# A change to a kernel

A Trainium2 kernel in Tile for eight cores. Each change is traced through the code before it is run; then its result is given, and at the end why.

## The inputs

From the reference program:

~~~python
D_MODEL = 1024
BATCH = 1
SEQ = 512
DEPTH = 2
CHUNK = 64
Q_BLOCK = 128
P_DIM = 256
MLA_HEADS = 8
MLA_NOPE = 64
MLA_ROPE = 32
MLA_V = 64
Q_LORA = 256
KV_LORA = 256
ROPE_BASE = 10000.0
SB_HEADS = 8
SB_DIM = 64
FOX_HEADS = 16
FOX_DIM = 64
D_FF = ((-(-8 * D_MODEL // 3)) + 255) // 256 * 256
DEEPNORM_ALPHA = (2.0 * DEPTH) ** 0.25
DEEPNORM_BETA = (8.0 * DEPTH) ** -0.25
N_EVEN = (DEPTH + 1) // 2
N_ODD = DEPTH // 2
IN_A = Q_LORA + KV_LORA + MLA_ROPE
IN_B = 3 * SB_HEADS * SB_DIM
IN_C = 3 * FOX_HEADS * FOX_DIM + FOX_HEADS
MIX_A = MLA_HEADS * MLA_V + SB_HEADS * SB_DIM
MIX_C = FOX_HEADS * FOX_DIM
kernel_name = "hybrid_mla_stickbreak_fox_deepnorm"
_drawn_inputs = setup_float32
def setup_float32(seed: int = 0) -> dict:
    key = jax.random.key(0)
    ks = iter(jax.random.split(key, 32))
    def dense(shape, fan_in, scale=1.0):
        return jax.random.normal(next(ks), shape, jnp.float32) * (fan_in ** -0.5) * scale
    def gain(shape):
        return 1.0 + 0.02 * jax.random.normal(next(ks), shape, jnp.float32)
    def bias(shape):
        return 0.02 * jax.random.normal(next(ks), shape, jnp.float32)
    return {
        "x": jax.random.normal(next(ks), (BATCH, SEQ, D_MODEL), jnp.float32),
        "p": jax.random.normal(next(ks), (DEPTH, BATCH, SEQ, P_DIM), jnp.float32),
        "a_w_in": dense((N_EVEN, D_MODEL, IN_A + IN_B), D_MODEL),
        "a_q_norm": gain((N_EVEN, Q_LORA)),
        "a_w_uq": dense((N_EVEN, Q_LORA, MLA_HEADS * (MLA_NOPE + MLA_ROPE)), Q_LORA),
        "a_kv_norm": gain((N_EVEN, KV_LORA)),
        "a_w_ukv": dense((N_EVEN, KV_LORA, MLA_HEADS * (MLA_NOPE + MLA_V)), KV_LORA),
        "a_w_out": dense((N_EVEN, MIX_A, D_MODEL), MIX_A, DEEPNORM_BETA),
        "c_w_in": dense((N_ODD, D_MODEL, IN_C), D_MODEL),
        "c_b_f": jax.random.uniform(next(ks), (N_ODD, FOX_HEADS), jnp.float32, 1.0, 4.0),
        "c_w_out": dense((N_ODD, MIX_C, D_MODEL), MIX_C, DEEPNORM_BETA),
        "ffn_w1": dense((DEPTH, D_MODEL, D_FF), D_MODEL),
        "ffn_w3": dense((DEPTH, D_MODEL, D_FF), D_MODEL),
        "ffn_w2": dense((DEPTH, D_FF, D_MODEL), D_FF, DEEPNORM_BETA),
        "ln1_g": gain((DEPTH, D_MODEL)),
        "ln1_b": bias((DEPTH, D_MODEL)),
        "ln2_g": gain((DEPTH, D_MODEL)),
        "ln2_b": bias((DEPTH, D_MODEL)),
        "ple_w_proj": dense((DEPTH, P_DIM, D_MODEL), P_DIM),
        "ple_w_gate": dense((DEPTH, D_MODEL, D_MODEL), D_MODEL),
        "ple_b_gate": bias((DEPTH, D_MODEL)),
    }
def setup_float32(seed=0):
    import zlib
    import numpy as np
    out = dict(_drawn_inputs(seed))
    spreads = {}
    factors = {'a_q_norm': 8.0, 'a_kv_norm': 8.0, 'ple_b_gate': 8.0}
    for name, (base, spread) in spreads.items():
        noise = np.random.default_rng([zlib.crc32(name.encode()), seed]).standard_normal(out[name].shape)
        drawn = base * np.exp(spread * noise) if base else spread * noise
        out[name] = __import__('jax').numpy.asarray(drawn.astype(out[name].dtype))
    for name, factor in factors.items():
        out[name] = (out[name] * factor).astype(out[name].dtype)
    return out
def setup_inputs():
    return {k: jnp.asarray(v).astype(jnp.bfloat16) for k, v in setup_float32(0).items()}
~~~

## The kernel

This version passes the check below. Parts that the changes do not touch are left out, as marked.

~~~python
import numpy as np
from concourse import mybir
import concourse.bass as bass
from concourse.kernels.custom_comms.mesh import tile_mesh_allgather_device, tile_mesh_alltoall_device
BF = mybir.dt.bfloat16
F32 = mybir.dt.float32
FP = mybir.dt.float16
AF = mybir.ActivationFunctionType
ALU = mybir.AluOpType
AX = mybir.AxisListType
SYNC = mybir.DependencyInfo(mybir.DependencyClass.Sync, mybir.DependencyReason.DATA)
RG = [list(range(8))]
ALL = ("core_a", "core_b", "hbm")
ALPHA = float(4.0 ** 0.25)
NEG = -1.0e30
def input_shard_spec():
    return {
        "a_w_uq": (None, None, ALL),
        "a_w_ukv": (None, None, ALL),
        "ffn_w1": (None, None, ALL),
        "ffn_w3": (None, None, ALL),
        "ffn_w2": (None, ALL, None),
    }
# ... lines 24 to 58 left out
    qrt = np.concatenate([c, c, s, s], axis=1).T
    return bfc, krt, np.ascontiguousarray(qrt).astype(np.float32)
BNAMES = ["ident", "negtri", "negones", "m_mla", "m_cau", "m_sbT", "m_01", "e4", "sel0", "sel1", "ah", "al", "tri", "gm", "misc"]
def kernel(tc, ins, outs):
    nc = tc.nc
    out = outs[0]
    pe, act, dve, pool = nc.tensor, nc.scalar, nc.vector, nc.gpsimd
    bfc, krt, qrt = _tables()
    import ml_dtypes
    d_id = nc.inline_tensor(np.ascontiguousarray(bfc[:, 0:128]).astype(ml_dtypes.bfloat16), name="c_id")
    d_bfc = nc.inline_tensor(np.ascontiguousarray(bfc[:, 128:]).astype(ml_dtypes.bfloat16), name="c_bf")
    d_krt = nc.inline_tensor(krt, name="c_krt")
    d_qrt = nc.inline_tensor(qrt, name="c_qrt")
    pid = nc.partition_id()
    with tc.sbuf_pool(name="sb", bufs=1) as sb, tc.psum_pool(name="ps", bufs=1) as ps:
        def T(shape, dt, name, tag=None, bufs=1):
            return sb.tile(shape, dt, name=name, tag=tag or name, bufs=bufs)
        EV = {}
        def PT(name, tag="S", shape=(128, 512), dt=F32):
            return ps.tile(list(shape), dt, name=name, tag=tag, bufs={"S": 3, "T": 2, "A": 3}[tag])
        def after(d, ev):
            if ev is not None:
                tc.add_manual_dep(d.ins, ev.ins.name, SYNC, reason="paced load")
        def ld(o, i, ev=None):
            d = nc.sync.dma_start(out=o, in_=i)
            after(d, ev)
            return d
        mk = T([1, 1], F32, "mk")
        def mark():
            return tc.keep_in_program_order(pool.memset(mk[:], 0.0))
        ci = T([128, 128], BF, "ci")
        cb = T([128, 128 * (len(BNAMES) - 1)], BF, "cb")
        C = {n: cb[:, (i - 1) * 128:i * 128] for i, n in enumerate(BNAMES)}
        C["ident"] = ci[:]
        idh = T([128, 128], FP, "idh")
        krs = T([64, 64], F32, "krs")
        qrs = T([128, 512], F32, "qrs")
        x_own = T([64, 1024], BF, "x_own")
# ... lines 97 to 100 left out
        wc = T([128, 8, 544], BF, "wc")
# ... lines 102 to 106 left out
        xoT = T([128, 8, 64], BF, "xoT")
        xsend = T([128, 2, 8, 32], BF, "xsend")
        xall0 = [T([128, 8, 8, 32], BF, "xin%d" % h, tag="xall%d" % h) for h in range(2)]
        tp = PT("tp_xo", "T", (128, 1024), BF)
        for k in range(8):
            pe.transpose(tp[:, k * 64:(k + 1) * 64], x_own[:, k * 128:(k + 1) * 128], C["ident"][0:64, 0:64])
        EV["xs"] = dve.tensor_copy(xsend[:].rearrange("p h k t -> p k h t"), tp[:, 0:512].rearrange("p (k h t) -> p k h t", k=8, h=2))
        dve.tensor_copy(xoT[:].rearrange("p k t -> p (k t)"), tp[:, 0:512])
        for h in range(2):
            tile_mesh_allgather_device(tc, xall0[h][:].rearrange("p r k t -> p r (k t)"), xsend[:, h].rearrange("p k t -> p (k t)"),
                                       "R p f -> S p R f", replica_groups=RG, stream="AB"[h])
        wsb = T([128, 8, 3, 64], BF, "wsb")
        for j in range(3):
            ld(wsb[:, :, j, :], ins["a_w_in"][0][:, bass.ds(pid * 64 + 544 + 512 * j, 64)].rearrange("(k p) n -> p k n", p=128), EV["xs"])
        ld(cb[:], d_bfc[:, :], EV["xs"])
        uq = T([128, 2, 96], BF, "uq")
        ukv = T([128, 2, 128], BF, "ukv")
        gq = T([128, 2, 2], BF, "gq")
        ld(gq[:, 0, :], ins["a_q_norm"][0].rearrange("(f p) -> p f", p=128), EV["xs"])
        ld(gq[:, 1, :], ins["a_kv_norm"][0].rearrange("(f p) -> p f", p=128), EV["xs"])
        ld(uq[:], ins["a_w_uq"][0].rearrange("(f p) n -> p f n", p=128), EV["xs"])
        ld(ukv[:], ins["a_w_ukv"][0].rearrange("(f p) n -> p f n", p=128), EV["xs"])
        wout, gate, proj, w1, w3, w2 = {}, {}, {}, {}, {}, {}
        vec4 = T([4, 5, 2, 256], BF, "vec4")
        p_own = T([128, 256], BF, "p_own")
# ... lines 132 to 134 left out
        nhalf = T([128, 1], F32, "nhalf")
# ... lines 136 to 146 left out
        def p_wout(l):
            wout[l] = t = T([128, 8, 1024], BF, "wout%d" % l, tag="wout")
            if l == 0:
                v = ins["a_w_out"][0].rearrange("(j r p) n -> j p r n", j=2, p=64)
                return [(t[j * 64:(j + 1) * 64, q * 4:q * 4 + 4, :], v[j][:, q * 4:q * 4 + 4, :]) for q in range(2) for j in range(2)]
            v = ins["c_w_out"][0].rearrange("(k p) n -> p k n", p=128)
            return [(t[:, q:q + 2, :], v[:, q:q + 2, :]) for q in range(0, 8, 2)]
        def p_big(dst, key, name, src, tag, nk=8, step=2):
# ... lines 155 to 157 left out
        def p_w13(l):
            r = []
            for d, n in ((w1, "w1"), (w3, "w3")):
                d[l] = t = T([128, 8, 352], BF, "%s_%d" % (n, l), tag=n)
                v = ins["ffn_" + n][l].rearrange("(k p) n -> p k n", p=128)
                r += [(t[:, q * 4:q * 4 + 4, :], v[:, q * 4:q * 4 + 4, :]) for q in range(2)]
            return r
# ... lines 165 to 168 left out
        def p_vec():
            return [(vec4[:, j, :, :], ins[n].rearrange("l (g f) -> g l f", g=4))
                    for j, n in enumerate(["ln1_g", "ln1_b", "ln2_g", "ln2_b", "ple_b_gate"])]
# ... lines 172 to 180 left out
        def fetch(ev, *lists):
            for l in lists:
                for o, i in l:
                    ld(o, i, ev)
        pool.tensor_copy(idh[:], C["ident"])
        pool.tensor_scalar(out=aid[:], in0=C["ident"], scalar1=ALPHA, scalar2=None, op0=ALU.mult)
        uqs = T([128, 2, 128], FP, "uqs")
        ukvs = T([128, 2, 128], FP, "ukvs")
        gqf = T([128, 2, 2], F32, "gqf")
        def prep_small():
            dve.tensor_copy(gqf[:], gq[:])
            for f in range(2):
                dve.tensor_scalar(out=uqs[:, f, 0:96], in0=uq[:, f, :], scalar1=gqf[:, 0, f:f + 1], scalar2=float(96.0 ** -0.5), op0=ALU.mult, op1=ALU.mult)
                dve.tensor_scalar(out=uqs[:, f, 96:112], in0=uqs[:, f, 80:96], scalar1=-1.0, scalar2=None, op0=ALU.mult)
                dve.tensor_copy(uqs[:, f, 112:128], uqs[:, f, 64:80])
                dve.tensor_scalar(out=ukvs[:, f, :], in0=ukv[:, f, :], scalar1=gqf[:, 1, f:f + 1], scalar2=None, op0=ALU.mult)
            dve.tensor_copy(tri[:], C["tri"])
            dve.tensor_copy(gmat[:], C["gm"])
            dve.tensor_copy(nmask[:], C["misc"][:, 0:1])
        cps = PT("cps", "A")
        for k in range(8):
            st, sp_ = (k == 0), (k == 7)
            pe.matmul(cps[0:64, 0:256], xoT[:, k, :], wc[:, k, 0:256], start=st, stop=sp_, skip_group_check=True)
            pe.matmul(cps[64:128, 0:256], xoT[:, k, :], wc[:, k, 256:512], start=st, stop=sp_, skip_group_check=True)
        kps_ = PT("krps", "A")
        for k in range(8):
            pe.matmul(kps_[0:64, 0:32], xoT[:, k, :], wc[:, k, 512:544], start=(k == 0), stop=(k == 7))
        junk = T([128, 256], BF, "junk", bufs=2)
        ss = T([128, 1], F32, "ss")
        act.activation(junk[:], cps[:, 0:256], AF.Square, scale=1.0 / 16, accum_out=ss[:])
        msq = T([128, 1], F32, "msq")
        dve.tensor_scalar(out=msq[:], in0=ss[:], scalar1=1e-6, scalar2=None, op0=ALU.add)
        rr = T([128, 1], F32, "rr")
        pool.tensor_tensor(out=rr[:], in0=msq[:], in1=nhalf[:], op=ALU.pow)
        krt_ = T([64, 128], FP, "krtile")
        pool.memset(krt_[:, 0:64], 0.0)
        ka = T([64, 32], F32, "ka")
        kb_ = T([64, 32], F32, "kb_")
        dve.tensor_tensor(out=ka[:], in0=kps_[0:64, 0:32], in1=krs[:, 0:32], op=ALU.mult)
        dve.tensor_tensor(out=kb_[:, 0:16], in0=kps_[0:64, 16:32], in1=krs[:, 32:48], op=ALU.mult)
        dve.tensor_tensor(out=kb_[:, 16:32], in0=kps_[0:64, 0:16], in1=krs[:, 48:64], op=ALU.mult)
        dve.tensor_tensor(out=krt_[:, 64:96], in0=ka[:], in1=kb_[:], op=ALU.add)
        dve.tensor_tensor(out=krt_[:, 96:128], in0=ka[:], in1=kb_[:], op=ALU.add)
        cn = T([128, 256], FP, "cn")
        dve.tensor_scalar(out=cn[:], in0=cps[:, 0:256], scalar1=rr[:, 0:1], scalar2=None, op0=ALU.mult)
        tp = PT("tp_c", "T", (128, 1024), FP)
        for f in range(2):
            pe.transpose(tp[:, f * 128:(f + 1) * 128], cn[:, f * 128:(f + 1) * 128], idh[:])
        pe.transpose(tp[:, 256:320], krt_[:], idh[0:64, 0:64])
        cT = T([128, 320], FP, "cT")
        ev_c = dve.tensor_copy(cT[:], tp[:, 0:320])
        cTa = T([128, 8, 320], FP, "cTa")
        tile_mesh_allgather_device(tc, cTa[:], cT[:], "R p f -> S p R f", replica_groups=RG, stream="A")
        EV["c"] = ev_c
        prep_small()
        qTs, kTs = T([64, 512], BF, "qTs"), T([64, 512], BF, "kTs")
        vs = T([128, 4, 64], BF, "vs")
        qTm, kTm = T([128, 512], FP, "qTm"), T([128, 512], FP, "kTm")
        vm = T([128, 4, 64], FP, "vm")
        qTf, kTf = T([128, 512], BF, "qTf"), T([128, 512], BF, "kTf")
        vf = T([128, 4, 128], BF, "vf")
        sp4 = T([128, 4, 4], F32, "sp4")
        spc = T([128, 3, 4], F32, "spc")
        a4 = T([4, 512], BF, "a4")
        sbsp = {}
        vb = T([128, 5, 2, 256], F32, "vb")
        def prep_vectors():
            for j in range(4):
                t = PT("vps%d" % j, "A")
                pe.matmul(t[:], C["e4"][0:4, :], vec4[:, j].rearrange("p l f -> p (l f)"), start=True, stop=True)
                (act.copy if j % 2 else dve.tensor_copy)(vb[:, j].rearrange("p l f -> p (l f)"), t[:])
        pT = T([128, 2, 128], BF, "pT")
        phalf = {}
        def prep_p():
            tp = PT("tp_p", "T", (128, 1024), BF)
            for f in range(2):
                pe.transpose(tp[:, f * 128:(f + 1) * 128], p_own[:, f * 128:(f + 1) * 128], C["ident"])
            dve.tensor_copy(pT[:].rearrange("p f t -> p (f t)"), tp[:, 0:256])
            for l in range(2):
                for h in range(2):
                    t = PT("pp%d%d" % (l, h), "A")
                    i = l * 2 + h
                    for f in range(2):
                        for g in range(4):
                            pe.matmul(t[g * 32:(g + 1) * 32, 0:256], pT[:, f, i * 32:(i + 1) * 32], proj[l][:, f, g * 256:(g + 1) * 256],
                                      start=(f == 0), stop=(f == 1), tile_position=(0, g * 32), skip_group_check=True)
                    d = T([128, 256], F32, "ph%d%d" % (l, h))
                    act.activation(d[:], t[:, 0:256], AF.Copy, scale=0.5)
                    phalf[l, h] = d
        def sb_qkv(h):
            hs = slice(h * 256, (h + 1) * 256)
            xa = xall0[h]
            qk = PT("sbqk", "S")
            for k in range(8):
                pe.matmul(qk[:, 0:256].rearrange("p (r t) -> p r t", r=8), wsb[:, k, 0:2, :].rearrange("p j n -> p (j n)"), xa[:, :, k, :], start=(k == 0), stop=(k == 7))
            act.activation(qTs[:, hs], qk[0:64, 0:256], AF.Copy, scale=0.125)
            dve.tensor_copy(kTs[:, hs], qk[64:128, 0:256])
            v = PT("sbv", "S")
            for b in range(2):
                for k in range(8):
                    for r in range(4):
                        pe.matmul(v[r * 32:(r + 1) * 32, b * 64:(b + 1) * 64], xa[:, b * 4 + r, k, :], wsb[:, k, 2, :],
                                  start=(k == 0 and b == 0), stop=(k == 7), tile_position=(0, r * 32), skip_group_check=True)
            dve.tensor_copy(vs[:, h * 2:h * 2 + 2, :].rearrange("p b n -> p (b n)"), v[:, 0:128])
        def sb_softplus(h):
            Z = {}
            nkb = h * 2 + 2
            for pr in range(nkb // 2):
                z = PT("sbz%d" % pr, "SA"[h])
                for j in range(2):
                    kb = pr * 2 + j
                    c0 = 128 if kb == h * 2 + 1 else 0
                    Z[kb] = (z, j * 256, c0)
                    pe.matmul(z[:, j * 256 + c0:(j + 1) * 256], kTs[:, kb * 128:(kb + 1) * 128], qTs[:, h * 256 + c0:(h + 1) * 256],
                              start=(j == 0), stop=False, skip_group_check=True)
            sp = T([128, nkb, 256], BF, "sbsp%d" % h)
            for kb in range(nkb):
                z, o, c0 = Z[kb]
                act.activation(sp[:, kb, c0:256], z[:, o + c0:o + 256], AF.Softplus)
                if kb >= h * 2:
                    dve.tensor_tensor(out=sp[:, kb, c0:c0 + 128], in0=sp[:, kb, c0:c0 + 128], in1=C["m_01"], op=ALU.mult)
            sbsp[h] = (sp, Z, nkb)
        def sb_exp(h):
            sp, Z, nkb = sbsp[h]
            A = T([128, nkb, 256], BF, "sba%d" % h)
            for kb in range(nkb - 1, -1, -1):
# ... lines 307 to 317 left out
                else:
                    act.activation(A[:, o:o + 2, :].rearrange("p k t -> p (k t)"), z[:, 0:512], AF.Exp)
            sbsp[h] = (A, Z, nkb)
        def sb_pv(h, O):
            A, Z, nkb = sbsp[h]
            for kb in range(nkb):
                c0 = Z[kb][2]
                pe.matmul(O[64:128, c0:256], vs[:, kb, :], A[:, kb, c0:256], start=(kb == 0), stop=(kb == nkb - 1), skip_group_check=True)
        def mla_qkv(h):
            hs = slice(h * 256, (h + 1) * 256)
            def cr(f, j):
                o = f * 128 + j * 64 + h * 32
                return cTa[:, :, o:o + 32]
            qp = PT("mq", "S")
            for f in range(2):
                pe.matmul(qp[:, 0:256].rearrange("p (r t) -> p r t", r=8), uqs[:, f, :], cr(f, 0), start=(f == 0), stop=(f == 1))
            act.copy(qTm[0:64, hs], qp[0:64, 0:256])
# ... lines 335 to 347 left out
        def softmax_block(h, b, q_ap, k_ap, mask, aug, v_of, O, o0, nm):
            Q = h * 2 + b
            n = (Q + 1) * 128
            S = PT("S" + nm, "S")
            pe.matmul(S[:, 0:n], q_ap, k_ap(n), start=True, stop=False, skip_group_check=True)
            if aug is not None:
                pe.matmul(S[:, 0:n], aug, a4[:, 0:n], start=False, stop=False, skip_group_check=True)
# ... lines 355 to 358 left out
            P = T([128, 512], dt_, "P", bufs=4)
            act.activation(P[:, 0:n], S[:, 0:n], AF.Exp, bias=st[:, 1:2], accum_out=st[:, 2:3])
            dve.reciprocal(st[:, 3:4], st[:, 2:3])
            dve.tensor_scalar(out=P[:, 0:n], in0=P[:, 0:n], scalar1=st[:, 3:4], scalar2=None, op0=ALU.mult)
            tp = PT("tp_P", "T", (128, 1024), dt_)
            for kb in range(Q + 1):
                pe.transpose(tp[:, kb * 128:(kb + 1) * 128], P[:, kb * 128:(kb + 1) * 128], id_)
            Pt = T([128, 512], dt_, "Pt", bufs=4)
            if b == 0:
                dve.tensor_copy(Pt[:, 0:n], tp[:, 0:n])
            else:
                act.copy(Pt[:, 0:n], tp[:, 0:n])
            for kb in range(Q + 1):
                pe.matmul(O[o0:o0 + 64, b * 128:(b + 1) * 128], v_of(kb), Pt[:, kb * 128:(kb + 1) * 128],
                          start=(kb == 0), stop=(kb == Q), skip_group_check=True)
        xw = {}
        def exch_o(h, l, O):
            s = T([128, 256], BF, "osend%d" % h)
            EV["o", h, l] = dve.tensor_copy(s[:], O[:, 0:256])
            r = T([128, 8, 32], BF, "orecv%d_%d" % (h, l))
            tile_mesh_alltoall_device(tc, r[:], s[:].rearrange("p (s t) -> p s t", s=8), replica_groups=RG, stream="AB"[h])
            return r
        def layer_norm(Y, l, which, h):
            st6 = T([128, 6], F32, "st6", bufs=2)
            dve.bn_stats(st6[:], Y[:, 0:256])
            st2 = T([128, 2], F32, "st2", bufs=2)
            dve.bn_aggr(st2[:], st6[:])
            dve.scalar_tensor_tensor(out=st2[:, 1:2], in0=st2[:, 0:1], scalar=st2[:, 0:1], in1=st2[:, 1:2], op0=ALU.mult, op1=ALU.add)
            pe.matmul(Y[:, 256:258], gmat[:], st2[:], start=False, stop=True, skip_group_check=True)
            ms = T([128, 4], F32, "ms", bufs=2)
            dve.tensor_copy(ms[:, 0:2], Y[:, 256:258])
            dve.scalar_tensor_tensor(out=ms[:, 2:3], in0=ms[:, 0:1], scalar=ms[:, 0:1], in1=ms[:, 1:2], op0=ALU.mult, op1=ALU.subtract, reverse1=True)
# ... lines 391 to 393 left out
            dve.scalar_tensor_tensor(out=t[:], in0=Y[:, 0:256], scalar=ms[:, 0:1], in1=vb[:, which * 2, l, :], op0=ALU.subtract, op1=ALU.mult)
            xb = T([128, 256], BF, "xb", bufs=2)
            dve.scalar_tensor_tensor(out=xb[:], in0=t[:], scalar=rs[:, 0:1], in1=vb[:, which * 2 + 1, l, :], op0=ALU.mult, op1=ALU.add)
            def full():
                x = T([128, 256], F32, "xres%d" % h, bufs=2)
                dve.scalar_tensor_tensor(out=x[:], in0=t[:], scalar=rs[:, 0:1], in1=vb[:, which * 2 + 1, l, :], op0=ALU.mult, op1=ALU.add)
                return x
            return xb, full
        def to_featmajor(xb, h, nm):
            tp = PT("tp_" + nm, "T", (128, 1024), BF)
            for c in range(2):
                pe.transpose(tp[:, c * 128:(c + 1) * 128], xb[:, c * 128:(c + 1) * 128], C["ident"])
            s = T([128, 2, 4, 32], BF, "fm%d" % h, bufs=2)
            EV["x", h] = dve.tensor_copy(s[:].rearrange("p c g t -> p (c g t)"), tp[:, 0:256])
            return s
        def gather_fm(s, h):
            r = T([128, 8, 2, 4, 32], BF, "xall%d" % h, bufs=1)
            tile_mesh_allgather_device(tc, r[:].rearrange("p r c g t -> p r (c g t)"), s[:].rearrange("p c g t -> p (c g t)"),
                                       "R p f -> S p R f", replica_groups=RG, stream="AB"[h])
            return r
        def out_proj(h, l, r, xres):
            Y = PT("Y", "A")
# ... lines 416 to 428 left out
        def ffn(h, l, xa):
            u = T([128, 3, 256], BF, "u%d" % h)
            for m in range(3):
                M = 128 if m < 2 else 96
                ab = PT("ab", "S")
                for j, w in enumerate((w1[l], w3[l])):
                    for kc in range(8):
                        g, c = kc // 2, kc % 2
# ... lines 437 to 442 left out
                dve.scalar_tensor_tensor(out=u[0:M, m, :], in0=v[0:M, :], scalar=0.5, in1=ab[0:M, 256:512], op0=ALU.mult, op1=ALU.mult)
            s = T([128, 8, 8, 32], BF, "fsend%d" % h)
            for bp in range(4):
                f2 = PT("f2", "S")
                for m in range(3):
                    M = 128 if m < 2 else 96
                    for j in range(2):
# ... lines 450 to 459 left out
            tile_mesh_alltoall_device(tc, r[:].rearrange("p r b t -> p r (b t)"), s[:].rearrange("p s b t -> p s (b t)"), replica_groups=RG, stream="AB"[h])
            return r
        def ffn_sum(h, r, xres):
            Y = PT("Y2", "A")
# ... lines 464 to 471 left out
        def ple(h, l, x2, fm):
# ... lines 473 to 481 left out
            dve.scalar_tensor_tensor(out=th[:], in0=th[:], scalar=1.0, in1=phalf[l, h][:], op0=ALU.add, op1=ALU.mult)
            xb = T([128, 256], BF, "xb", bufs=2)
            dve.tensor_tensor(out=xb[:], in0=th[:], in1=x2[:], op=ALU.add)
            def full():
                x3 = T([128, 256], F32, "xres%d" % h, bufs=2)
                dve.tensor_tensor(out=x3[:], in0=th[:], in1=x2[:], op=ALU.add)
                return x3
            return xb, full
        def fox_qkv(h, xa):
# ... lines 491 to 496 left out
                    pe.matmul(qk[:, j * 256:(j + 1) * 256].rearrange("p (r t) -> p r t", r=8), wfx[:, kc, j * 128:(j + 1) * 128], rh(kc), start=(kc == 0), stop=(kc == 7), skip_group_check=True)
            act.activation(qTf[:, hs], qk[:, 0:256], AF.Copy, scale=0.125)
            dve.tensor_copy(kTf[:, hs], qk[:, 256:512])
            v = PT("fv", "S")
            for b in range(2):
                pe.matmul(v[:, b * 130:b * 130 + 130], onesrow[:], bfb[:], start=True, stop=False, skip_group_check=True)
                for kc in range(8):
# ... lines 504 to 510 left out
            for b in range(2):
                Q = h * 2 + b
                if Q == 0:
                    dve.tensor_copy(spc[:, 0, :], sp4[:, 0, :])
                elif Q < 3:
                    dve.tensor_tensor(out=spc[:, Q, :], in0=spc[:, Q - 1, :], in1=sp4[:, Q, :], op=ALU.add)
            c4 = PT("c4", "A")
            for b in range(2):
                Q = h * 2 + b
                if Q:
                    pe.matmul(c4[0:4, b * 128:(b + 1) * 128], spc[:, Q - 1, :], ones32[:], start=(b == 0), stop=False, skip_group_check=True)
                pe.matmul(c4[0:4, b * 128:(b + 1) * 128], sp4[:, Q, :], tri[:], start=(Q == 0), stop=True, skip_group_check=True)
            hi = T([4, 256], BF, "hi4", bufs=2)
            dve.tensor_copy(hi[:], c4[0:4, 0:256])
            dve.scalar_tensor_tensor(out=a4[:, hs], in0=hi[:], scalar=nmask[0:4, :], in1=c4[0:4, 0:256], op0=ALU.mult, op1=ALU.add)
        def half_prog(h):
            sb_qkv(h)
            sb_softplus(h)
            yield
            sb_exp(h)
            mla_qkv(h)
            O = PT("O", "A")
            for b in range(2):
                Q = h * 2 + b
                softmax_block(h, b, qTm[:, Q * 128:(Q + 1) * 128], lambda n: kTm[:, 0:n], C["m_mla"], None, lambda kb: vm[:, kb, :], O, 0, "m")
            sb_pv(h, O)
            r = exch_o(h, 0, O)
            loads("o0", h)
            xres = None
            for l in range(2):
                yield
                Y = out_proj(h, l, r, xres)
                xb, full = layer_norm(Y, l, 0, h)
                xa = gather_fm(to_featmajor(xb, h, "x1"), h)
                x1 = full()
                loads("x1_%d" % l, h)
                yield
                fr = ffn(h, l, xa)
                loads("f%d" % l, h)
                yield
                Y = ffn_sum(h, fr, x1)
                xb, full = layer_norm(Y, l, 1, h)
                fm = to_featmajor(xb, h, "x2")
                x2 = full()
                xb, full = ple(h, l, x2, fm)
                if l == 0:
                    xa = gather_fm(to_featmajor(xb, h, "x3"), h)
                    xres = full()
                    loads("x3", h)
                    yield
                    fox_qkv(h, xa)
                    O = PT("O", "A")
                    for hd in range(2):
                        for b in range(2):
                            Q = h * 2 + b
                            softmax_block(h, b, qTf[hd * 64:(hd + 1) * 64, Q * 128:(Q + 1) * 128], lambda n, hd=hd: kTf[hd * 64:(hd + 1) * 64, 0:n],
                                          C["m_cau"], C["sel%d" % hd][0:4, :], lambda kb, hd=hd: vf[:, kb, hd * 64:(hd + 1) * 64], O, hd * 64, "f")
                    r = exch_o(h, 1, O)
                    loads("o1", h)
            fin = T([128, 8, 256], BF, "xall%d" % h, bufs=1)
            tile_mesh_allgather_device(tc, fin[:], xb[:], "R p f -> S p R f", replica_groups=RG, stream="AB"[h])
            for g in range(4):
                (nc.sync if g % 2 else act).dma_start(out=out[0, h * 256:(h + 1) * 256, g * 256:(g + 1) * 256].rearrange("(r t) f -> t r f", r=8), in_=fin[g * 32:(g + 1) * 32])
        pend = {}
        def loads(stage, h):
# ... lines 576 to 585 left out
                fetch(EV["x", 1], w[:2])
            elif key == ("f0", 0):
                fetch(EV["f", 0], pend["wout1"][2:])
                prep_p()
            elif key == ("f0", 1):
                w = pend["w13"] = p_w13(1)
                fetch(EV["f", 1], w[:2])
# ... lines 593 to 598 left out
                fetch(EV["o", 0, 1], pend["gate1"][:2])
            elif key == ("o1", 1):
                fetch(EV["o", 1, 1], pend["gate1"][2:])
        A_, B_ = half_prog(0), half_prog(1)
        def step(g):
            try:
                next(g)
                return True
            except StopIteration:
                return False
        fetch(EV["c"], [(qrs[64:128, :], d_qrt[:, :])], p_wout(0), p_vec(), p_w13(0))
        step(A_)
        step(B_)
        step(A_)
        prep_vectors()
        la = lb = True
        while la or lb:
            lb = step(B_)
            la = step(A_)
~~~

## The check

Each version is built for the chip and then run in the instruction-level simulator with its race detector on. The run must end, and the outputs must be finite and agree with the reference within bounds. A version can fail by a data race, a semaphore race, a deadlock, NaN or inf, wrong values, a read of memory that it has not written, or a refusal by the build. The simulator fills memory that was never written with NaN and refuses most reads of bytes that still belong to an earlier tile. Tile gives a tile its slot at its first write; tiles of one tag take their slots in the order in which the code first writes them, while other ready work may be reordered; a deadlock over slots is found when the kernel is built.

## Change 1, to the kernel above

~~~diff
--- before.py
+++ after.py
@@ -59,10 +59,56 @@
     qrt = np.concatenate([c, c, s, s], axis=1).T
     return bfc, krt, np.ascontiguousarray(qrt).astype(np.float32)
 BNAMES = ["ident", "negtri", "negones", "m_mla", "m_cau", "m_sbT", "m_01", "e4", "sel0", "sel1", "ah", "al", "tri", "gm", "misc"]
+class PEW:
+    def __init__(self, eng):
+        self.eng, self.t = eng, 0.0
+    def _cost(self, o, rhs, mul):
+        n = 1
+        for d in o.shape[1:]:
+            n *= d
+        c = max(n / 2400.0, 0.027) + 0.002
+        if rhs.dtype == F32:
+            c *= 4
+        self.t += c * mul
+    def matmul(self, o, l, r, **kw):
+        m = o.shape[0]
+        self._cost(o, r, m / 128.0 if m in (32, 64) else 1.0)
+        return self.eng.matmul(o, l, r, **kw)
+    def transpose(self, o, i, ident):
+        self._cost(o, i, 1.0)
+        return self.eng.transpose(o, i, ident)
+class Proc:
+    def __init__(self, gen, ready=0.0, parent=None, rank=0):
+        self.gen, self.ready, self.parent, self.kids, self.rank = gen, ready, parent, 0, rank
+def run_procs(pe, procs, idle):
+    live = list(procs)
+    while live:
+        p = min(live, key=lambda q: (max(q.ready, pe.t), q.ready, q.rank))
+        if p.ready > pe.t:
+            idle(p.ready - pe.t)
+            pe.t = max(pe.t, p.ready)
+        try:
+            y = next(p.gen)
+        except StopIteration:
+            live.remove(p)
+            if p.parent is not None:
+                p.parent.kids -= 1
+                p.parent.ready = max(p.parent.ready, pe.t)
+                if p.parent.kids == 0:
+                    live.append(p.parent)
+            continue
+        if isinstance(y, list):
+            live.remove(p)
+            p.kids, p.ready = len(y), pe.t
+            live.extend(Proc(g, pe.t, p, p.rank + j * 0.01) for j, g in enumerate(y))
+        elif isinstance(y, tuple):
+            p.ready = max(pe.t, y[1])
+        else:
+            p.ready = pe.t + y
 def kernel(tc, ins, outs):
     nc = tc.nc
     out = outs[0]
-    pe, act, dve, pool = nc.tensor, nc.scalar, nc.vector, nc.gpsimd
+    pe, act, dve, pool = PEW(nc.tensor), nc.scalar, nc.vector, nc.gpsimd
     bfc, krt, qrt = _tables()
     import ml_dtypes
     d_id = nc.inline_tensor(np.ascontiguousarray(bfc[:, 0:128]).astype(ml_dtypes.bfloat16), name="c_id")
@@ -75,7 +121,7 @@
             return sb.tile(shape, dt, name=name, tag=tag or name, bufs=bufs)
         EV = {}
         def PT(name, tag="S", shape=(128, 512), dt=F32):
-            return ps.tile(list(shape), dt, name=name, tag=tag, bufs={"S": 3, "T": 2, "A": 3}[tag])
+            return ps.tile(list(shape), dt, name=name, tag=tag, bufs={"S": 3, "T": 2, "A": 2, "D": 1}[tag])
         def after(d, ev):
             if ev is not None:
                 tc.add_manual_dep(d.ins, ev.ins.name, SYNC, reason="paced load")
@@ -83,9 +129,6 @@
             d = nc.sync.dma_start(out=o, in_=i)
             after(d, ev)
             return d
-        mk = T([1, 1], F32, "mk")
-        def mark():
-            return tc.keep_in_program_order(pool.memset(mk[:], 0.0))
         ci = T([128, 128], BF, "ci")
         cb = T([128, 128 * (len(BNAMES) - 1)], BF, "cb")
         C = {n: cb[:, (i - 1) * 128:i * 128] for i, n in enumerate(BNAMES)}
@@ -107,25 +150,6 @@
         xoT = T([128, 8, 64], BF, "xoT")
         xsend = T([128, 2, 8, 32], BF, "xsend")
         xall0 = [T([128, 8, 8, 32], BF, "xin%d" % h, tag="xall%d" % h) for h in range(2)]
-        tp = PT("tp_xo", "T", (128, 1024), BF)
-        for k in range(8):
-            pe.transpose(tp[:, k * 64:(k + 1) * 64], x_own[:, k * 128:(k + 1) * 128], C["ident"][0:64, 0:64])
-        EV["xs"] = dve.tensor_copy(xsend[:].rearrange("p h k t -> p k h t"), tp[:, 0:512].rearrange("p (k h t) -> p k h t", k=8, h=2))
-        dve.tensor_copy(xoT[:].rearrange("p k t -> p (k t)"), tp[:, 0:512])
-        for h in range(2):
-            tile_mesh_allgather_device(tc, xall0[h][:].rearrange("p r k t -> p r (k t)"), xsend[:, h].rearrange("p k t -> p (k t)"),
-                                       "R p f -> S p R f", replica_groups=RG, stream="AB"[h])
-        wsb = T([128, 8, 3, 64], BF, "wsb")
-        for j in range(3):
-            ld(wsb[:, :, j, :], ins["a_w_in"][0][:, bass.ds(pid * 64 + 544 + 512 * j, 64)].rearrange("(k p) n -> p k n", p=128), EV["xs"])
-        ld(cb[:], d_bfc[:, :], EV["xs"])
-        uq = T([128, 2, 96], BF, "uq")
-        ukv = T([128, 2, 128], BF, "ukv")
-        gq = T([128, 2, 2], BF, "gq")
-        ld(gq[:, 0, :], ins["a_q_norm"][0].rearrange("(f p) -> p f", p=128), EV["xs"])
-        ld(gq[:, 1, :], ins["a_kv_norm"][0].rearrange("(f p) -> p f", p=128), EV["xs"])
-        ld(uq[:], ins["a_w_uq"][0].rearrange("(f p) n -> p f n", p=128), EV["xs"])
-        ld(ukv[:], ins["a_w_ukv"][0].rearrange("(f p) n -> p f n", p=128), EV["xs"])
         wout, gate, proj, w1, w3, w2 = {}, {}, {}, {}, {}, {}
         vec4 = T([4, 5, 2, 256], BF, "vec4")
         p_own = T([128, 256], BF, "p_own")
@@ -197,42 +221,72 @@
             dve.tensor_copy(tri[:], C["tri"])
             dve.tensor_copy(gmat[:], C["gm"])
             dve.tensor_copy(nmask[:], C["misc"][:, 0:1])
-        cps = PT("cps", "A")
-        for k in range(8):
-            st, sp_ = (k == 0), (k == 7)
-            pe.matmul(cps[0:64, 0:256], xoT[:, k, :], wc[:, k, 0:256], start=st, stop=sp_, skip_group_check=True)
-            pe.matmul(cps[64:128, 0:256], xoT[:, k, :], wc[:, k, 256:512], start=st, stop=sp_, skip_group_check=True)
-        kps_ = PT("krps", "A")
-        for k in range(8):
-            pe.matmul(kps_[0:64, 0:32], xoT[:, k, :], wc[:, k, 512:544], start=(k == 0), stop=(k == 7))
-        junk = T([128, 256], BF, "junk", bufs=2)
-        ss = T([128, 1], F32, "ss")
-        act.activation(junk[:], cps[:, 0:256], AF.Square, scale=1.0 / 16, accum_out=ss[:])
-        msq = T([128, 1], F32, "msq")
-        dve.tensor_scalar(out=msq[:], in0=ss[:], scalar1=1e-6, scalar2=None, op0=ALU.add)
-        rr = T([128, 1], F32, "rr")
-        pool.tensor_tensor(out=rr[:], in0=msq[:], in1=nhalf[:], op=ALU.pow)
-        krt_ = T([64, 128], FP, "krtile")
-        pool.memset(krt_[:, 0:64], 0.0)
-        ka = T([64, 32], F32, "ka")
-        kb_ = T([64, 32], F32, "kb_")
-        dve.tensor_tensor(out=ka[:], in0=kps_[0:64, 0:32], in1=krs[:, 0:32], op=ALU.mult)
-        dve.tensor_tensor(out=kb_[:, 0:16], in0=kps_[0:64, 16:32], in1=krs[:, 32:48], op=ALU.mult)
-        dve.tensor_tensor(out=kb_[:, 16:32], in0=kps_[0:64, 0:16], in1=krs[:, 48:64], op=ALU.mult)
-        dve.tensor_tensor(out=krt_[:, 64:96], in0=ka[:], in1=kb_[:], op=ALU.add)
-        dve.tensor_tensor(out=krt_[:, 96:128], in0=ka[:], in1=kb_[:], op=ALU.add)
-        cn = T([128, 256], FP, "cn")
-        dve.tensor_scalar(out=cn[:], in0=cps[:, 0:256], scalar1=rr[:, 0:1], scalar2=None, op0=ALU.mult)
-        tp = PT("tp_c", "T", (128, 1024), FP)
-        for f in range(2):
-            pe.transpose(tp[:, f * 128:(f + 1) * 128], cn[:, f * 128:(f + 1) * 128], idh[:])
-        pe.transpose(tp[:, 256:320], krt_[:], idh[0:64, 0:64])
-        cT = T([128, 320], FP, "cT")
-        ev_c = dve.tensor_copy(cT[:], tp[:, 0:320])
+        EXG = {}
         cTa = T([128, 8, 320], FP, "cTa")
-        tile_mesh_allgather_device(tc, cTa[:], cT[:], "R p f -> S p R f", replica_groups=RG, stream="A")
-        EV["c"] = ev_c
-        prep_small()
+        wsb = T([128, 8, 3, 64], BF, "wsb")
+        uq = T([128, 2, 96], BF, "uq")
+        ukv = T([128, 2, 128], BF, "ukv")
+        gq = T([128, 2, 2], BF, "gq")
+        def proc_c():
+            yield ("at", 13.0)
+            tp = PT("tp_xo", "T", (128, 1024), BF)
+            for k in range(8):
+                pe.transpose(tp[:, k * 64:(k + 1) * 64], x_own[:, k * 128:(k + 1) * 128], C["ident"][0:64, 0:64])
+            EV["xs"] = dve.tensor_copy(xsend[:].rearrange("p h k t -> p k h t"), tp[:, 0:512].rearrange("p (k h t) -> p k h t", k=8, h=2))
+            dve.tensor_copy(xoT[:].rearrange("p k t -> p (k t)"), tp[:, 0:512])
+            for h in range(2):
+                tile_mesh_allgather_device(tc, xall0[h][:].rearrange("p r k t -> p r (k t)"), xsend[:, h].rearrange("p k t -> p (k t)"),
+                                           "R p f -> S p R f", replica_groups=RG, stream="AB"[h])
+            for j in range(3):
+                ld(wsb[:, :, j, :], ins["a_w_in"][0][:, bass.ds(pid * 64 + 544 + 512 * j, 64)].rearrange("(k p) n -> p k n", p=128), EV["xs"])
+            ld(cb[:], d_bfc[:, :], EV["xs"])
+            ld(gq[:, 0, :], ins["a_q_norm"][0].rearrange("(f p) -> p f", p=128), EV["xs"])
+            ld(gq[:, 1, :], ins["a_kv_norm"][0].rearrange("(f p) -> p f", p=128), EV["xs"])
+            ld(uq[:], ins["a_w_uq"][0].rearrange("(f p) n -> p f n", p=128), EV["xs"])
+            ld(ukv[:], ins["a_w_ukv"][0].rearrange("(f p) n -> p f n", p=128), EV["xs"])
+            yield ("at", 15.0)
+            cps = PT("cps", "A")
+            kps_ = PT("krps", "A")
+            for q in range(2):
+                for k in range(q * 4, q * 4 + 4):
+                    st, sp_ = (k == 0), (k == 7)
+                    pe.matmul(cps[0:64, 0:256], xoT[:, k, :], wc[:, k, 0:256], start=st, stop=sp_, skip_group_check=True)
+                    pe.matmul(cps[64:128, 0:256], xoT[:, k, :], wc[:, k, 256:512], start=st, stop=sp_, skip_group_check=True)
+                for k in range(q * 4, q * 4 + 4):
+                    pe.matmul(kps_[0:64, 0:32], xoT[:, k, :], wc[:, k, 512:544], start=(k == 0), stop=(k == 7))
+                if q == 0:
+                    yield ("at", 16.6)
+            junk = T([128, 256], BF, "junk", bufs=2)
+            ss = T([128, 1], F32, "ss")
+            act.activation(junk[:], cps[:, 0:256], AF.Square, scale=1.0 / 16, accum_out=ss[:])
+            msq = T([128, 1], F32, "msq")
+            dve.tensor_scalar(out=msq[:], in0=ss[:], scalar1=1e-6, scalar2=None, op0=ALU.add)
+            rr = T([128, 1], F32, "rr")
+            pool.tensor_tensor(out=rr[:], in0=msq[:], in1=nhalf[:], op=ALU.pow)
+            krt_ = T([64, 128], FP, "krtile")
+            pool.memset(krt_[:, 0:64], 0.0)
+            ka = T([64, 32], F32, "ka")
+            kb_ = T([64, 32], F32, "kb_")
+            dve.tensor_tensor(out=ka[:], in0=kps_[0:64, 0:32], in1=krs[:, 0:32], op=ALU.mult)
+            dve.tensor_tensor(out=kb_[:, 0:16], in0=kps_[0:64, 16:32], in1=krs[:, 32:48], op=ALU.mult)
+            dve.tensor_tensor(out=kb_[:, 16:32], in0=kps_[0:64, 0:16], in1=krs[:, 48:64], op=ALU.mult)
+            dve.tensor_tensor(out=krt_[:, 64:96], in0=ka[:], in1=kb_[:], op=ALU.add)
+            dve.tensor_tensor(out=krt_[:, 96:128], in0=ka[:], in1=kb_[:], op=ALU.add)
+            cn = T([128, 256], FP, "cn")
+            dve.tensor_scalar(out=cn[:], in0=cps[:, 0:256], scalar1=rr[:, 0:1], scalar2=None, op0=ALU.mult)
+            yield 2.5
+            tp = PT("tp_c", "T", (128, 1024), FP)
+            for f in range(2):
+                pe.transpose(tp[:, f * 128:(f + 1) * 128], cn[:, f * 128:(f + 1) * 128], idh[:])
+            pe.transpose(tp[:, 256:320], krt_[:], idh[0:64, 0:64])
+            cT = T([128, 320], FP, "cT")
+            ev_c = dve.tensor_copy(cT[:], tp[:, 0:320])
+            tile_mesh_allgather_device(tc, cTa[:], cT[:], "R p f -> S p R f", replica_groups=RG, stream="C")
+            EXG["c"] = pe.t + 4.8
+            prep_small()
+            fetch(ev_c, [(qrs[64:128, :], d_qrt[:, :])], p_wout(0), p_vec(), p_w13(0))
+            yield ("at", 30.0)
+            prep_vectors()
         qTs, kTs = T([64, 512], BF, "qTs"), T([64, 512], BF, "kTs")
         vs = T([128, 4, 64], BF, "vs")
         qTm, kTm = T([128, 512], FP, "qTm"), T([128, 512], FP, "kTm")
@@ -252,6 +306,7 @@
         pT = T([128, 2, 128], BF, "pT")
         phalf = {}
         def prep_p():
+            yield ("at", 56.0)
             tp = PT("tp_p", "T", (128, 1024), BF)
             for f in range(2):
                 pe.transpose(tp[:, f * 128:(f + 1) * 128], p_own[:, f * 128:(f + 1) * 128], C["ident"])
@@ -270,11 +325,13 @@
         def sb_qkv(h):
             hs = slice(h * 256, (h + 1) * 256)
             xa = xall0[h]
+            yield ("at", 20.5 if h == 0 else 22.0)
             qk = PT("sbqk", "S")
             for k in range(8):
                 pe.matmul(qk[:, 0:256].rearrange("p (r t) -> p r t", r=8), wsb[:, k, 0:2, :].rearrange("p j n -> p (j n)"), xa[:, :, k, :], start=(k == 0), stop=(k == 7))
             act.activation(qTs[:, hs], qk[0:64, 0:256], AF.Copy, scale=0.125)
             dve.tensor_copy(kTs[:, hs], qk[64:128, 0:256])
+            yield 0
             v = PT("sbv", "S")
             for b in range(2):
                 for k in range(8):
@@ -283,10 +340,11 @@
                                   start=(k == 0 and b == 0), stop=(k == 7), tile_position=(0, r * 32), skip_group_check=True)
             dve.tensor_copy(vs[:, h * 2:h * 2 + 2, :].rearrange("p b n -> p (b n)"), v[:, 0:128])
         def sb_softplus(h):
+            yield 0.5
             Z = {}
             nkb = h * 2 + 2
             for pr in range(nkb // 2):
-                z = PT("sbz%d" % pr, "SA"[h])
+                z = PT("sbz%d" % pr, "SSA"[h + pr])
                 for j in range(2):
                     kb = pr * 2 + j
                     c0 = 128 if kb == h * 2 + 1 else 0
@@ -300,6 +358,7 @@
                 if kb >= h * 2:
                     dve.tensor_tensor(out=sp[:, kb, c0:c0 + 128], in0=sp[:, kb, c0:c0 + 128], in1=C["m_01"], op=ALU.mult)
             sbsp[h] = (sp, Z, nkb)
+            yield (2.8 if h == 0 else 2.0)
         def sb_exp(h):
             sp, Z, nkb = sbsp[h]
             A = T([128, nkb, 256], BF, "sba%d" % h)
@@ -318,6 +377,7 @@
                 else:
                     act.activation(A[:, o:o + 2, :].rearrange("p k t -> p (k t)"), z[:, 0:512], AF.Exp)
             sbsp[h] = (A, Z, nkb)
+            yield 0
         def sb_pv(h, O):
             A, Z, nkb = sbsp[h]
             for kb in range(nkb):
@@ -328,6 +388,7 @@
             def cr(f, j):
                 o = f * 128 + j * 64 + h * 32
                 return cTa[:, :, o:o + 32]
+            yield ("at", EXG["c"])
             qp = PT("mq", "S")
             for f in range(2):
                 pe.matmul(qp[:, 0:256].rearrange("p (r t) -> p r t", r=8), uqs[:, f, :], cr(f, 0), start=(f == 0), stop=(f == 1))
@@ -348,6 +409,7 @@
         def softmax_block(h, b, q_ap, k_ap, mask, aug, v_of, O, o0, nm):
             Q = h * 2 + b
             n = (Q + 1) * 128
+            yield 0
             S = PT("S" + nm, "S")
             pe.matmul(S[:, 0:n], q_ap, k_ap(n), start=True, stop=False, skip_group_check=True)
             if aug is not None:
@@ -360,6 +422,7 @@
             act.activation(P[:, 0:n], S[:, 0:n], AF.Exp, bias=st[:, 1:2], accum_out=st[:, 2:3])
             dve.reciprocal(st[:, 3:4], st[:, 2:3])
             dve.tensor_scalar(out=P[:, 0:n], in0=P[:, 0:n], scalar1=st[:, 3:4], scalar2=None, op0=ALU.mult)
+            yield 1.3 + n / 512.0 * 1.3
             tp = PT("tp_P", "T", (128, 1024), dt_)
             for kb in range(Q + 1):
                 pe.transpose(tp[:, kb * 128:(kb + 1) * 128], P[:, kb * 128:(kb + 1) * 128], id_)
@@ -368,6 +431,7 @@
                 dve.tensor_copy(Pt[:, 0:n], tp[:, 0:n])
             else:
                 act.copy(Pt[:, 0:n], tp[:, 0:n])
+            yield 0.3 + n / 512.0 * 0.3
             for kb in range(Q + 1):
                 pe.matmul(O[o0:o0 + 64, b * 128:(b + 1) * 128], v_of(kb), Pt[:, kb * 128:(kb + 1) * 128],
                           start=(kb == 0), stop=(kb == Q), skip_group_check=True)
@@ -384,6 +448,7 @@
             st2 = T([128, 2], F32, "st2", bufs=2)
             dve.bn_aggr(st2[:], st6[:])
             dve.scalar_tensor_tensor(out=st2[:, 1:2], in0=st2[:, 0:1], scalar=st2[:, 0:1], in1=st2[:, 1:2], op0=ALU.mult, op1=ALU.add)
+            yield 1.1
             pe.matmul(Y[:, 256:258], gmat[:], st2[:], start=False, stop=True, skip_group_check=True)
             ms = T([128, 4], F32, "ms", bufs=2)
             dve.tensor_copy(ms[:, 0:2], Y[:, 256:258])
@@ -394,6 +459,7 @@
             dve.scalar_tensor_tensor(out=t[:], in0=Y[:, 0:256], scalar=ms[:, 0:1], in1=vb[:, which * 2, l, :], op0=ALU.subtract, op1=ALU.mult)
             xb = T([128, 256], BF, "xb", bufs=2)
             dve.scalar_tensor_tensor(out=xb[:], in0=t[:], scalar=rs[:, 0:1], in1=vb[:, which * 2 + 1, l, :], op0=ALU.mult, op1=ALU.add)
+            yield 1.9
             def full():
                 x = T([128, 256], F32, "xres%d" % h, bufs=2)
                 dve.scalar_tensor_tensor(out=x[:], in0=t[:], scalar=rs[:, 0:1], in1=vb[:, which * 2 + 1, l, :], op0=ALU.mult, op1=ALU.add)
@@ -430,6 +496,7 @@
             u = T([128, 3, 256], BF, "u%d" % h)
             for m in range(3):
                 M = 128 if m < 2 else 96
+                yield 0
                 ab = PT("ab", "S")
                 for j, w in enumerate((w1[l], w3[l])):
                     for kc in range(8):
@@ -443,6 +510,7 @@
                 dve.scalar_tensor_tensor(out=u[0:M, m, :], in0=v[0:M, :], scalar=0.5, in1=ab[0:M, 256:512], op0=ALU.mult, op1=ALU.mult)
             s = T([128, 8, 8, 32], BF, "fsend%d" % h)
             for bp in range(4):
+                yield (0.6 if bp == 0 else 0)
                 f2 = PT("f2", "S")
                 for m in range(3):
                     M = 128 if m < 2 else 96
@@ -482,6 +550,7 @@
             dve.scalar_tensor_tensor(out=th[:], in0=th[:], scalar=1.0, in1=phalf[l, h][:], op0=ALU.add, op1=ALU.mult)
             xb = T([128, 256], BF, "xb", bufs=2)
             dve.tensor_tensor(out=xb[:], in0=th[:], in1=x2[:], op=ALU.add)
+            yield 1.4
             def full():
                 x3 = T([128, 256], F32, "xres%d" % h, bufs=2)
                 dve.tensor_tensor(out=x3[:], in0=th[:], in1=x2[:], op=ALU.add)
@@ -497,6 +566,7 @@
                     pe.matmul(qk[:, j * 256:(j + 1) * 256].rearrange("p (r t) -> p r t", r=8), wfx[:, kc, j * 128:(j + 1) * 128], rh(kc), start=(kc == 0), stop=(kc == 7), skip_group_check=True)
             act.activation(qTf[:, hs], qk[:, 0:256], AF.Copy, scale=0.125)
             dve.tensor_copy(kTf[:, hs], qk[:, 256:512])
+            yield 0
             v = PT("fv", "S")
             for b in range(2):
                 pe.matmul(v[:, b * 130:b * 130 + 130], onesrow[:], bfb[:], start=True, stop=False, skip_group_check=True)
@@ -514,6 +584,7 @@
                     dve.tensor_copy(spc[:, 0, :], sp4[:, 0, :])
                 elif Q < 3:
                     dve.tensor_tensor(out=spc[:, Q, :], in0=spc[:, Q - 1, :], in1=sp4[:, Q, :], op=ALU.add)
+            yield 0.9
             c4 = PT("c4", "A")
             for b in range(2):
                 Q = h * 2 + b
@@ -523,50 +594,56 @@
             hi = T([4, 256], BF, "hi4", bufs=2)
             dve.tensor_copy(hi[:], c4[0:4, 0:256])
             dve.scalar_tensor_tensor(out=a4[:, hs], in0=hi[:], scalar=nmask[0:4, :], in1=c4[0:4, 0:256], op0=ALU.mult, op1=ALU.add)
+        def fox_block_gens(h, O):
+            r = []
+            for b in range(2):
+                for hd in range(2):
+                    Q = h * 2 + b
+                    r.append(softmax_block(h, b, qTf[hd * 64:(hd + 1) * 64, Q * 128:(Q + 1) * 128], lambda n, hd=hd: kTf[hd * 64:(hd + 1) * 64, 0:n],
+                                           C["m_cau"], C["sel%d" % hd][0:4, :], lambda kb, hd=hd: vf[:, kb, hd * 64:(hd + 1) * 64], O, hd * 64, "f"))
+            return r
         def half_prog(h):
-            sb_qkv(h)
-            sb_softplus(h)
-            yield
-            sb_exp(h)
-            mla_qkv(h)
+            yield from sb_qkv(h)
+            yield from sb_softplus(h)
+            yield from sb_exp(h)
+            yield from mla_qkv(h)
             O = PT("O", "A")
-            for b in range(2):
-                Q = h * 2 + b
-                softmax_block(h, b, qTm[:, Q * 128:(Q + 1) * 128], lambda n: kTm[:, 0:n], C["m_mla"], None, lambda kb: vm[:, kb, :], O, 0, "m")
+            yield 0.8
+            yield [softmax_block(h, b, qTm[:, (h * 2 + b) * 128:(h * 2 + b + 1) * 128], lambda n: kTm[:, 0:n], C["m_mla"], None,
+                                 lambda kb: vm[:, kb, :], O, 0, "m") for b in range(2)]
             sb_pv(h, O)
             r = exch_o(h, 0, O)
             loads("o0", h)
+            yield 3.6
             xres = None
             for l in range(2):
-                yield
                 Y = out_proj(h, l, r, xres)
-                xb, full = layer_norm(Y, l, 0, h)
+                xb, full = yield from layer_norm(Y, l, 0, h)
                 xa = gather_fm(to_featmajor(xb, h, "x1"), h)
                 x1 = full()
                 loads("x1_%d" % l, h)
-                yield
-                fr = ffn(h, l, xa)
+                yield 4.8
+                fr = yield from ffn(h, l, xa)
                 loads("f%d" % l, h)
-                yield
+                yield 4.8
                 Y = ffn_sum(h, fr, x1)
-                xb, full = layer_norm(Y, l, 1, h)
+                xb, full = yield from layer_norm(Y, l, 1, h)
                 fm = to_featmajor(xb, h, "x2")
                 x2 = full()
-                xb, full = ple(h, l, x2, fm)
+                yield 0.5
+                xb, full = yield from ple(h, l, x2, fm)
                 if l == 0:
                     xa = gather_fm(to_featmajor(xb, h, "x3"), h)
                     xres = full()
                     loads("x3", h)
-                    yield
-                    fox_qkv(h, xa)
+                    yield 4.8
+                    yield from fox_qkv(h, xa)
                     O = PT("O", "A")
-                    for hd in range(2):
-                        for b in range(2):
-                            Q = h * 2 + b
-                            softmax_block(h, b, qTf[hd * 64:(hd + 1) * 64, Q * 128:(Q + 1) * 128], lambda n, hd=hd: kTf[hd * 64:(hd + 1) * 64, 0:n],
-                                          C["m_cau"], C["sel%d" % hd][0:4, :], lambda kb, hd=hd: vf[:, kb, hd * 64:(hd + 1) * 64], O, hd * 64, "f")
+                    yield 0.9
+                    yield fox_block_gens(h, O)
                     r = exch_o(h, 1, O)
                     loads("o1", h)
+                    yield 3.6
             fin = T([128, 8, 256], BF, "xall%d" % h, bufs=1)
             tile_mesh_allgather_device(tc, fin[:], xb[:], "R p f -> S p R f", replica_groups=RG, stream="AB"[h])
             for g in range(4):
@@ -586,7 +663,6 @@
                 fetch(EV["x", 1], w[:2])
             elif key == ("f0", 0):
                 fetch(EV["f", 0], pend["wout1"][2:])
-                prep_p()
             elif key == ("f0", 1):
                 w = pend["w13"] = p_w13(1)
                 fetch(EV["f", 1], w[:2])
@@ -599,19 +675,11 @@
                 fetch(EV["o", 0, 1], pend["gate1"][:2])
             elif key == ("o1", 1):
                 fetch(EV["o", 1, 1], pend["gate1"][2:])
-        A_, B_ = half_prog(0), half_prog(1)
-        def step(g):
-            try:
-                next(g)
-                return True
-            except StopIteration:
-                return False
-        fetch(EV["c"], [(qrs[64:128, :], d_qrt[:, :])], p_wout(0), p_vec(), p_w13(0))
-        step(A_)
-        step(B_)
-        step(A_)
-        prep_vectors()
-        la = lb = True
-        while la or lb:
-            lb = step(B_)
-            la = step(A_)
+        dum = T([128, 512], BF, "dum")
+        pool.memset(dum[:], 0.0)
+        dps = PT("dps", "D")
+        def idle(t):
+            pass
+        pe.t = 9.0
+        with tc.manual_schedule(engines={mybir.EngineType.PE}):
+            run_procs(pe, [Proc(proc_c(), 0), Proc(half_prog(0), 0, None, 1), Proc(half_prog(1), 0, None, 2), Proc(prep_p(), 0, None, 3)], idle)
~~~

### Trace

1. Hunks in order.
 - `PEW`, `Proc`, `run_procs` are added. They are build-time clocks that decide the order in which generators emit code; `pe` becomes a wrapper.
 - `PT`: tag A goes from 3 to 2 slots and tag D gets 1. `mk`/`mark` go.
 - The x gather, early loads and c projection move into `proc_c`. The c gather goes from stream A to "C".
 - `prep_vectors` moves to time 30, `prep_p` to 56.
 - `sbz1` of half 1 sits on tag A; both `sbz0` sit on S.
 - `yield`s are put into the stages. `softmax_block` has three, so blocks overlap; fox runs four per half together.
 - The driver becomes `run_procs` under `manual_schedule` for PE. `dum` and `dps` are added.

2. PSUM space: S 3 + T 2 + A 2 + D 1 = 8 slots of 2 KiB, which is the 8 banks the Trainium skill gives. `dps` is never written. `dum` adds 1 KiB per partition, written and never read. Space closes.

3. Are new names set before use? `EXG["c"]` is set near 19.7 (13, 15, 16.6, then 2.5 more), and `mla_qkv` evaluates it near 26. `wout[0]`, `w1[0]` and `vec4` are fetched in that same step, before `out_proj` near 35. `phalf` is filled at 56, and the first `ple` comes after 60. How stream "C" behaves inside the gather helper is not printed; no fault is inferred from it.

4. Could two A slots lock up PE order? A half holds one A tile at a time with PE work pending: `sbz1`, then `O`, `Y`, `G`, `c4`. At 30, `vps` runs: `sb_exp(1)` has run near 27, `O` of half 0 is first written near 30.5 and `O` of half 1 near 32. At 56, `prep_p` finds both halves in `ffn`, which prints S tiles. Copies on ACT or DVE release `vps` and `pp` with no later PE instruction needed. Closed.

5. Do interleaved accumulation groups clear each other? The PV loop of a block has no `yield` inside, so its group finishes before another starts in that quadrant. `O[64:128]` and `O[0:64]` lie in different quadrants. The Trainium skill says a start clears bits, not data, so finished columns survive. Closed.

6. Are half 0's K and V emitted before half 1's use? `mla_qkv(0)` runs near 26.1 and the blocks of half 1 near 29. The fox stage keeps half 0 ahead as well. Closed.

7. Which slots does a split `softmax_block` hold over a yield? Segment 1 emits the S matmuls and the ACT `Exp` into `P = T([128, 512], dt_, "P", bufs=4)`. After `yield 1.3 + n / 512.0 * 1.3`, segment 2 emits the PE transposes that read P. So a P slot frees only by a later PE instruction, and an S slot frees only after `Exp`, which needs a P slot. Question: can eight segment 1s precede the first transpose?

8. Run `mla` first. There are two blocks per half, at most four P. Four slots suffice. Closed there.

9. Fox has four blocks per half. By hand, with N=256 costing 0.109:
 - The halves enter `ffn` near 43.6 and 45.8. Each `ab` costs 16 × 0.109 = 1.74, taking the visible kc loop as full; an `f2` costs about 0.65.
 - The alternation, with `prep_p` at 56, ends half 0 near 58.9 and half 1 near 60.2.
 - After 4.8, the normalisation yields, `ple` and the gather, `fox_qkv` is ready near 75.8 and 77.3.
 - `qk` of half 0 ends near 77.5 and of half 1 near 79.3. `v` ends near 80.3 and 81.3. `c4`, in F32 at four times cost, ends near 82.0 and 83.1.
 - With `yield 0.9`, half 0 submits its four blocks near 83.1 and half 1 is ready near 84.0.

10. Continue from there. S1 to S4 of half 0 (n = 128, 128, 256, 256) cost about 1.0 in all, so the clock reads 84.1. The first transpose is ready at about 83.3 + 1.3 + 0.325 = 84.9. Half 1 submits at 84.1; its kids' `yield 0` leaves them ready at 84.1. The key is `(max(q.ready, pe.t), q.ready, q.rank)`: once the clock passes both, the earlier ready wins. So S5 to S8 of half 1, ready at 84.1, all come before a transpose ready at 84.9, although their matmuls take the clock to about 86.

11. Now the slots. P1 to P4 take all four P slots. S5, S6 and S7 take the three S slots as S2, S3 and S4 free. Exp5 cannot write, since P5 needs P1 released by the transposes of block 1. So S5 to S7 stay held. S8 needs a fourth S slot and stands on PE before the first transpose. PE order is fixed by `manual_schedule(engines={mybir.EngineType.PE})`. S8 waits on Exp5, Exp5 on transpose 1, transpose 1 on S8: a cycle.

12. How firm is the alignment? The cycle needs half 1 to submit within about 1.8 of half 0; the estimate is 1.0. Parts of `ffn`, `ffn_sum`, `ple`, `fox_qkv` and `softmax_block` are left out, so costs there are approximate. If half 1 submitted after 84.9, transpose 1 would come first and the cycle would break.

13. Other held tiles: `st2` and `xb` have two slots and one pending use per half. `Pt` has four and would need seven blocks in segment 2 before a PV; the shorter second yield makes that unlikely. Closed.

14. Weighing: banks, groups, names and A slots close. The P/S/PE cycle in the fox stage is the one fault found, and it would be met while slots are scheduled at build. Its doubt is timing, with about 0.8 of margin. The forecast is a deadlock over slots.

Verdict before the run: it deadlocks (chance of passing: 25 in 100).

### Result

The version deadlocked.

~~~text
concourse.bass_interp.DeadlockException: Deadlock detected!
Tile P_1617 (needed by I-1618, InstActivation from kernel.py::422) is waiting for a slot of tag 'P' (without tag= or offset=, a tile's tag is its name) of pool 'sb' (bufs=4); all of that tag's slots are held by P_1577, P_1587, P_1597, P_1607.
Tile Sf_1641 (needed by I-1642, InstMatmult from kernel.py::76) is waiting for a slot of tag 'S' of pool 'ps' (bufs=3); all of that tag's slots are held by Sf_1611, Sf_1621, Sf_1631.
If the tiles on a line above must be live at the same time, raise bufs= for their tag or give some of them another tag.
Core 0, ins I-1619, InstReciprocal from kernel.py::423 deadlocked waiting for instruction I-1618, InstActivation from kernel.py::422 to complete in instruction I-1619
Core 0, ins I-1620, InstTensorScalarPtr from kernel.py::424 deadlocked waiting for instruction I-1619, InstReciprocal from kernel.py::423 to complete in instruction I-1620
Core 0, ins I-1620, InstTensorScalarPtr from kernel.py::424 deadlocked waiting for instruction I-1618, InstActivation from kernel.py::422 to complete in instruction I-1620
Core 0, ins I-1628, InstActivation from kernel.py::422 deadlocked waiting for instruction I-1618, InstActivation from kernel.py::422 to start in instruction I-1628
Core 0, ins I-1629, InstReciprocal from kernel.py::423 deadlocked waiting for instruction I-1628, InstActivation from kernel.py::422 to complete in instruction I-1629
Core 0, ins I-1630, InstTensorScalarPtr from kernel.py::424 deadlocked waiting for instruction I-1628, InstActivation from kernel.py::422 to complete in instruction I-1630
Core 0, ins I-1630, InstTensorScalarPtr from kernel.py::424 deadlocked waiting for instruction I-1629, InstReciprocal from kernel.py::423 to complete in instruction I-1630
Core 0, ins I-1638, InstActivation from kernel.py::422 deadlocked waiting for instruction I-1628, InstActivation from kernel.py::422 to start in instruction I-1638
[cut]
~~~

## Trying a fix

Step 11: P_1577 to P_1607 hold all four P slots, P_1617 waits, and Sf_1611, Sf_1621 and Sf_1631 block Sf_1641 before any fox transpose. The `yield` after P overlaps eight blocks. Four P slots per half suffice whatever the timing; `Pt` has the same shortage, so likewise.

~~~diff
--- before.py
+++ after.py
@@ -419,5 +419,5 @@
             dve.reduce_max(st[:, 1:2], S[:, 0:n], axis=AX.X, negate=True)
             dt_, id_ = (FP, idh[:]) if nm == "m" else (BF, C["ident"])
-            P = T([128, 512], dt_, "P", bufs=4)
+            P = T([128, (h + 1) * 256], dt_, "P%d" % h, bufs=4)
             act.activation(P[:, 0:n], S[:, 0:n], AF.Exp, bias=st[:, 1:2], accum_out=st[:, 2:3])
             dve.reciprocal(st[:, 3:4], st[:, 2:3])
@@ -427,5 +427,5 @@
             for kb in range(Q + 1):
                 pe.transpose(tp[:, kb * 128:(kb + 1) * 128], P[:, kb * 128:(kb + 1) * 128], id_)
-            Pt = T([128, 512], dt_, "Pt", bufs=4)
+            Pt = T([128, (h + 1) * 256], dt_, "Pt%d" % h, bufs=4)
             if b == 0:
                 dve.tensor_copy(Pt[:, 0:n], tp[:, 0:n])
~~~

A half never has more than four blocks in flight, so every `Exp` and every copy into `Pt` finds a slot, and the blocks' tiles of tags S and T drain without later PE work. Widths of 256 and 512 cover n. The two tags together grow by 4 KiB per partition; the SBUF total rests partly on left-out lines. A fault in a later stage or in stream "C" could have been hidden. A pass is the likelier result. Chance of passing: 77 in 100.

The patched version passed the check.

The run bears out that four slots per half for `P` and `Pt` remove the deadlock; it was not made on a chip. The patch cures the fault, keeps all overlap and gives up 4 KiB of SBUF per partition. "`Pt` has the same shortage" is too strong: no message shows it, and step 13 needs seven blocks in segment 2 before a PV. No run tested the `Pt` line alone.

## Why change 1 failed

The rule, from the message and the code: blocks open between the S matmul and the transposes must fit the slots of `P` and S taken together (four and three, so seven here) in the fixed PE order. A P slot is freed only by a later PE instruction, and a block that waits for one still holds its S slot. In the original kernel each block wrote its transposes before the next block's S matmul, and PE order was not fixed by hand, so no S matmul waiting for a slot had to stand in front of them.

On a chip. The build stops while the instructions are being ordered, so no program exists and nothing reaches a chip.

The trace in hindsight. The forecast was right, and step 11 names the exact cycle.

Step 10 is false in "its kids' `yield 0` leaves them ready at 84.1". This holds for the first kid only, which emits S5 before the others take their first step. Theirs becomes the clock after S5, later by at least 2 × (384/2400 + 0.002) = 0.324, by the visible matmuls. Step 12's "within about 1.8" therefore shrinks to at most about 1.5, and step 14's "about 0.8 of margin" to about 0.5. The order still held.

Steps 9, 10 and 12 rested on left-out lines for the times; the message settles the alignment doubt. The patched version passed, so this fault hid no second one that the check finds, apart from one in `Pt`, which the patch would also have cured.

To carry over. When a block is split by yields and interleaved under a manually fixed PE order, count how many first segments can be written before the first releasing PE instruction, and follow which slot each of them holds or waits for. A segment that waits for its second slot keeps its first, and the order locks up when a PE instruction in front of the releasing one needs a slot that this one must free.
